# A change to a kernel

A Trainium2 kernel in raw Bass. Each change is traced through the code before it is run; then its result is given, and at the end why.

## The inputs

From the reference program:

~~~python
D_MODEL = 1024
BATCH = 1
SEQ = 256
DEPTH = 1
HEAD_DIM = 64
N_MOBA_HEADS = 6
N_DIL_HEADS = 6
N_MEM_HEADS = 4
N_MEM = 256
MOBA_BLOCK = 256
MOBA_TOPK = 3
MOBA_QCHUNK = 128
DIL_PATTERNS = ((128, 1), (512, 4), (2048, 16))
DIL_BLOCK = 128
D_FF = 2816
CONV_WIDTH = 3
ROPE_THETA = 10000.0
EPS = 1e-6
N_BRANCHES = 3
MOBA_W = N_MOBA_HEADS * HEAD_DIM
DIL_W = N_DIL_HEADS * HEAD_DIM
MEM_W = N_MEM_HEADS * HEAD_DIM
IN_COLS = 3 * MOBA_W + 3 * DIL_W + MEM_W + N_BRANCHES * D_MODEL
DEPTH_2 = 2
D_MIX = D_MODEL
ATT_HEADS = 8
ATT_HD = 64
D_ATT = ATT_HEADS * ATT_HD
D_CONV = 256
CONV_GROUPS = 4
CONV_K = 31
D_RNN = 256
RNN_BLOCKS = 4
RNN_BD = D_RNN // RNN_BLOCKS
RNN_CONV_K = 4
RG_C = 8.0
Q_BLOCK = 128
Q0, Q1 = 0, D_ATT
K0, K1 = Q1, Q1 + D_ATT
V0, V1 = K1, K1 + D_ATT
F0, F1 = V1, V1 + ATT_HEADS
C0, C1 = F1, F1 + 2 * D_CONV
R0, R1 = C1, C1 + D_RNN
G0, G1 = R1, R1 + D_RNN
N_IN = G1
PEER_HEADS = 8
N_KEYS = 128
N_EXPERTS = N_KEYS * N_KEYS
D_KEY = 256
TOPK = 16
def setup_inputs(seed=0):
    out = dict(first_inputs(seed))
    for name, value in second_inputs(seed + 1).items():
        if name != "x":
            out[name + "_2"] = value
    return out
def setup_inputs(seed=0):
    import zlib
    import numpy as np
    out = dict(_drawn_inputs(seed))
    spreads = {}
    factors = {'mix_norm_g': 4.765,
     'mem_norm_g': 8.0,
     'moba_q_norm_g': 8.0,
     'moba_k_norm_g': 8.0,
     'dil_q_norm_g': 8.0,
     'dil_k_norm_g': 8.0,
     'mem_q_norm_g': 8.0,
     'mem_k_norm_g': 8.0,
     'ffn_norm_g': 2.737,
     'ffn_conv_b': 4.315,
     'norm1_g_2': 5.037,
     'conv_dw_b_2': 32.623,
     'conv_ln_g_2': 53.928,
     'conv_ln_b_2': 58.96,
     'rg_conv_b_2': 3.269,
     'rg_b_r_2': 39.494,
     'rg_b_i_2': 34.232,
     'norm2_g_2': 39.928,
     'final_g_2': 35.173}
    for name, (base, spread) in spreads.items():
        noise = np.random.default_rng([zlib.crc32(name.encode()), seed]).standard_normal(out[name].shape)
        drawn = base * np.exp(spread * noise) if base else spread * noise
        out[name] = __import__('jax').numpy.asarray(drawn.astype(out[name].dtype))
    for name, factor in factors.items():
        out[name] = (out[name] * factor).astype(out[name].dtype)
    return out
~~~

## The kernel

This version passes the check below. Parts that the changes do not touch are left out, as marked.

~~~python
from contextlib import ExitStack
import numpy as np
import concourse.bass as bass
from concourse import mybir
ALU = mybir.AluOpType
ACT = mybir.ActivationFunctionType
AX = mybir.AxisListType.X
F32 = mybir.dt.float32
I32 = mybir.dt.int32
U32 = mybir.dt.uint32
P = 128
EPS = 1e-6
# ... lines 13 to 18 left out
SLOT = 4096
NSLOT = 3
PAIR = 2048
# ... lines 22 to 27 left out
L_DW, L_DB, L_G, L_B, L_RW, L_RB, L_BR, L_BI, L_LAM, L_BF, L_END = 0, 62, 64, 66, 68, 76, 78, 80, 82, 84, 85
V_END = V_L + 2 * L_END
B_HEAD, B_N2, B_FIN, B_END = 0, 384, 384 + 2048, 384 + 3072
S_QKV, S_GATE, S_MEM, S_BRANCH, S_OUT, S_UP, S_DOWN, S_MIX, S_END = 0, 5, 11, 12, 15, 17, 28, 34, 56
# ... lines 32 to 34 left out
        self.key = key
# ... lines 36 to 41 left out
    def sem(self, name):
        if name not in self.sems:
            self.sems[name] = self.make(name)
        return self.sems[name]
    def up(self, name, *key):
        if self.by_name:
            return self.name(name, *key)
        n = self.counts[name] = self.counts.get(name, 0) + 1
        assert self.values.setdefault((name, key), n) == n, (name, key)
        return self.sem(name), 1
    def at(self, name, *key):
        if self.by_name:
            return self.name(name, *key)
        return self.sem(name), self.values.get((name, key), 1)
class Steps:
    def __init__(self, sem):
        self.sem, self.n = sem, 0
    def up(self):
        self.n += 1
        return self.sem, 1
    def now(self):
        return self.sem, self.n
# ... lines 64 to 66 left out
    def wait_ge(self, sem, value):
        if isinstance(sem, Name):
            self.eng.wait_ge(sem, value)
        elif self.seen.get(id(sem), 0) < value:
            self.eng.wait_ge(sem, value)
            self.seen[id(sem)] = value
# ... lines 73 to 89 left out
    def wait_ge(self, sem, value):
        if isinstance(sem, Name):
            self.way.append(("wait", sem.key))
        return self
    def then_inc(self, sem, value):
        if isinstance(sem, Name):
            self.way.append(("signal", sem.key))
        return self
# ... lines 98 to 101 left out
    def activation(self, out, src, func, **k):
        own = func not in (ACT.Copy, ACT.Identity, ACT.Square)
        return self.run(0.22 + 0.00073 * wide(src) + 0.19 * ("accum_out" in k), (ACT.Exp if func == ACT.Tanh else func) if own else None)
# ... lines 105 to 114 left out
class Room:
    def __init__(self, order, S, T, O, scr, hT, tmp):
        self.bank, self.S, self.T, self.O = order, S, T, O
        self.scr, self.hT, self.tmp = scr, hT, tmp
        self.tmps = [tmp[:, 512 * i:512 * i + 512] for i in range(6)]
def weave(main, filler):
    while True:
        try:
            next(main)
        except StopIteration as end:
            result = end.value
            break
        yield
        next(filler, None)
        yield
    for _ in filler:
        yield
    return result
class Unit:
    def __init__(self, group, col, nk, mask, counts, q, k, v, bias=None):
        self.group, self.col, self.nk, self.mask, self.counts = group, col, nk, mask, counts
# ... lines 136 to 144 left out
def program(nc, T, out):
    ctx = ExitStack()
    with ctx:
        def sb(name, cols, dt=F32):
            return ctx.enter_context(nc.sbuf_tensor(name, [P, cols], dt))
        sig = Signals(lambda name: ctx.enter_context(nc.semaphore(name)))
        up, at = sig.up, sig.at
# ... lines 152 to 158 left out
        hT = sb("hT", 2048)
# ... lines 160 to 164 left out
        arena = sb("arena", 4 * PAIR)
# ... lines 166 to 168 left out
        scr = sb("scr", 2816)
        keep = sb("keep", 2630)
        mixs = sb("mixs", 1024)
        tmp = sb("tmp", 3072)
        junk = sb("junk", 1024)
        cs = sb("cs", 2 * 128)
        sm = sb("sm", 1024)
# ... lines 176 to 180 left out
        psum = ctx.enter_context(nc.psum_tensor("psum", [P, 4096], F32))
        def bank(i):
            return psum[:, 512 * i:512 * i + 512]
# ... lines 184 to 189 left out
        x3 = x[:, :].rearrange("p (t d) -> p t d", t=2)
        k1T = kv1[:, 0:2048].rearrange("p (b t) -> p b t", b=8)
        v1 = kv1[:, 2048:4096].rearrange("p (t d) -> p t d", t=2)
# ... lines 193 to 196 left out
        mem3 = osb[:, :].rearrange("p (t d) -> p t d", t=2)
# ... lines 198 to 213 left out
        ef = junk[:, 512:768].rearrange("p (a h k) -> p a h k", a=2, h=8)
        gate = [sm[:, 384 + 128 * t:512 + 128 * t] for t in range(2)]
# ... lines 216 to 222 stand in the diff
            if i < 4:
                return arena[:, PAIR * i:PAIR * i + PAIR]
# ... lines 225 to 233 left out
        two = [300]
        def place(n):
            return n % 3 if n < two[0] else (two[0] + 1 + (n - two[0]) % 2) % 3
        def before(n):
            return n - 3 if n < two[0] else n - 2
        def filled(n):
            return sum(place(m) == place(n) for m in range(n + 1))
# ... lines 241 to 252 stand in the diff
            return [(0, 768, raw[:, 0:768]), (768, 384, v1[:, t, 0:384]), (1152, 768, raw[:, 768:1536]),
                    (1920, 384, v1[:, t, 384:768]), (2304, 256, raw[:, 1536:1792])]
# ... lines 255 to 274 left out
        def hT_tile(s):
            return room[s].hT[:, 0:1024].rearrange("p (k t) -> p k t", k=8)
        def hT_edge(s):
            return room[s].hT[:, 0:1040].rearrange("p (k t) -> p k t", k=8)
        def block_units(s, t):
            q1, units = qT1(s), []
            for g, (n, p0, vc, mask, counts) in enumerate(((3, 0, 0, mcau, None), (3, 3, 384, mdil, cdil), (2, 6, 768, None, None))):
                for j in range(n):
                    nk = 128 if t == 0 and mask is not None else 256
# ... lines 284 to 289 left out
        def mixer_units(s, t):
            scr_, nk = room[s].scr, 128 * (t + 1)
            qT = scr_[:, 1024:1536].rearrange("p (b t) -> p b t", b=4)
            Lh = scr_[0:104, 1536:2048].rearrange("p (h t) -> p h t", h=4)
            return grouped([Unit(
                0, 128 * j, nk, mcau, None,
                q=lambda h, j=j: qT[64 * h:64 * h + 64, j, :],
                k=lambda h, j=j: kT[64 * h:64 * h + 64, j, 0:nk],
                v=lambda h, c, j=j: v23[:, c, 128 * j + 64 * h:128 * j + 64 * h + 64],
# ... lines 299 to 305 stand in the diff
            return mx[:, i % 2, :], mx[:, 2 + i % 2, :]
# ... lines 307 to 327 left out
        def make_plan():
# ... lines 329 to 389 left out
                left = sum(left_of[e, s][at_step[e, s]] for s in (("B1", "M01"), ("M01", "Q01", "M10"), ("M10", "Q10", "M11"))[tile] for e in ENGINES)
# ... lines 391 to 452 left out
                        way += [("wait", ("down_mm", m)) for m in tensor[-4:-3]]
# ... lines 454 to 517 left out
            while True:
# ... lines 519 to 527 left out
                if going[e] is None:
# ... lines 529 to 538 left out
                    _, _, what = min(soon, key=lambda c: c[1])
                    plan[e].append(what)
                    going[e] = what[1], list(way_of(e, *what, now))
                if not go_on(e):
# ... lines 543 to 549 stand in the diff
            bank_free = {i: None for i in range(8)}
            def wait_bank(b):
                if bank_free[b] is not None:
                    w.wait_ge(*bank_free[b])
            def take(s):
# ... lines 555 to 558 left out
                else:
                    w.wait_ge(sig.sem("slab%d" % place(n)), 32 * filled(n))
                return slot(n), n
# ... lines 562 to 571 stand in the diff
                        ins.then_inc(*up(name, *key))
                    if k % 2:
                        yield 1
                consumed[n] = (name, *key)
            def feature_tile(s, b, hT_, name, *key):
# ... lines 577 to 579 left out
                for i in range(4):
                    for k in range(8):
                        ins = pe.matmul(bank(b)[:, 128 * i:128 * i + 128], wk[:, k, 128 * i:128 * i + 128], hT_[:, k, :],
                                        start=(k == 0), stop=(k == 7))
                    if i == 3:
                        ins.then_inc(*up(name, *key))
                    yield 1
                consumed[n] = (name, *key)
            def turn_tile(s, src, banks, turned, after, *key):
                for h in range(2):
                    b = banks[h]
                    w.wait_ge(*after)
                    wait_bank(b)
                    for i in range(4):
                        ins = pe.transpose(bank(b)[:, 128 * i:128 * i + 128], src[:, 128 * (4 * h + i):128 * (4 * h + i) + 128], ident)
                        if i == 3:
                            ins.then_inc(*up("turn", s, *key, h))
                    bank_free[b] = at(turned, s, *key, h)
                    yield
                yield
            def attention(s, units, ready):
# ... lines 601 to 616 stand in the diff
                    if u.counts is not None:
                        w.wait_ge(*at("att_counted", s, i, 1))
                    else:
                        w.wait_ge(*at("att_exp", s, i, 1))
                    wait_bank(b)
                    blocks = [e3[:, h, 128 * c:128 * c + 128] for h in range(2) for c in range(u.nk // 128)]
                    for j, block in enumerate(blocks):
                        ins = pe.transpose(bank(b)[:, 128 * j:128 * j + 128], block, ident)
                    ins.then_inc(*up("att_turn", s, i))
# ... lines 626 to 657 left out
            def block(t):
                s = "B%d" % t
                r = room[s]
                b_, scr_, hTt, hTe = r.bank, r.scr, hT_tile(s), hT_edge(s)
                raw, oT = scr_[:, 0:1792], qT1(s)
                act = scr_[:, 0:2816].rearrange("p (f t) -> p f t", f=22)
                begin(s)
                yield
# ... lines 666 to 672 stand in the diff
                    bank_free[b_[c % 2]] = at("qkv_out", t, c, sum(1 for _ in pieces(s, t, c)) - 1)
# ... lines 674 to 680 stand in the diff
                    for u in range(2):
                        b = b_[2 + u]
                        wait_bank(b)
                        for k in range(8):
                            ins = pe.matmul(bank(b), memT[:, k, 128 * u:128 * u + 128], wk[:, k, :], start=(k == 0), stop=(k == 7))
                        ins.then_inc(*up("mem_kv", u))
# ... lines 687 to 697 stand in the diff
                    yield
                    for _ in segments(s, t):
                        yield
                    w.wait_ge(*at("normed", t))
                    for i, (blocks, _) in enumerate(query_key_groups(s, t)):
                        b = b_[i % 2]
                        wait_bank(b)
                        for j, c in enumerate(blocks):
                            ins = pe.transpose(bank(b)[:, 128 * j:128 * j + 128], raw[:, 128 * c:128 * c + 128], ident)
                        ins.then_inc(*up("qk_turn", t, i))
                        bank_free[b] = at("qk_out", t, i)
                        yield
                    if t == 0:
                        b = b_[0]
                        wait_bank(b)
                        for i, (j, u) in enumerate(((0, 0), (0, 1), (1, 0), (1, 1))):
                            ins = pe.transpose(bank(b)[:, 128 * i:128 * i + 128], mem_k[:, u, 128 * j:128 * j + 128], ident)
# ... lines 715 to 724 stand in the diff
                        for h in range(2):
                            yield from token_tile(s, b_[h], hTt, "gates", t, 2 * br + h)
                            bank_free[b_[h]] = at("gates_out", t, 2 * br + h)
# ... lines 728 to 733 stand in the diff
                        for k in range(kb):
                            ins = pe.matmul(bank(b), oT[:, k0 + k, :], wk[:, k, 512 * h:512 * h + 512], start=(k == 0), stop=(k == kb - 1))
                        ins.then_inc(*up("branch", t, br, h))
# ... lines 737 to 747 left out
                yield from turn_tile(s, scr_[:, 1024:2048], b_[6:8], "turned_v", at("scaled", s, "f"), "f")
# ... lines 749 to 766 left out
                for c in range(6):
# ... lines 768 to 770 left out
                    for k in range(kb):
                        f = 4 * c + k
                        w.wait_ge(*at("ffn_act", t, f))
                        for h in range(2):
# ... lines 775 to 777 left out
                            ins = pe.matmul(bank(b), act[:, f, :], wk[:, k, 512 * h:512 * h + 512], start=(f == 0), stop=(f == 21))
                        if k == kb - 1:
                            ins.then_inc(*up("ffn_down", t, c))
                        yield 1
# ... lines 782 to 787 stand in the diff
                b_, scr_, tmp_ = r.bank, r.scr, r.tmp
                hTt = hT_tile(s)
                mixT = r.hT[:, 1024:2048].rearrange("p (k t) -> p k t", k=8)
# ... lines 791 to 795 left out
                yield from turn_tile(s, scr_[:, 0:1024], b_[6:8], "turned_v", at("scaled", s, "h"), "h")
                w.wait_ge(*at("turned_v", s, "h", 1))
# ... lines 798 to 883 left out
            def down(n):
# ... lines 885 to 888 left out
                for h in range(2):
# ... lines 890 to 892 left out
                    ins = pe.matmul(bank(b), diags_of(n), pair(slot_of[n])[:, 1024 + 512 * h:1536 + 512 * h], start=(k == 0), stop=(k == 127))
                ins.then_inc(*up("down_mm", n))
                if k == 127:
                    for h in range(2):
                        bank_free[ADD[h]] = at("peer_x", n // 128, h)
# ... lines 898 to 904 stand in the diff
            if measured:
                return measure(stage, pe)
# ... lines 907 to 912 left out
        def scalar_program(act, measured=False):
            w = Waits(act)
            def square(s, scratch, src, key, *after):
                t = int(s[-1])
                for done in after:
                    w.wait_ge(*done)
# ... lines 919 to 922 left out
            def rms_tile(s, scratch, key, *after):
                t = int(s[-1])
                square(s, scratch, x3[:, t, :], key, *after)
                yield
                root(s, key, sm[:, 641 + 3 * t:642 + 3 * t])
                yield
            def turn_tile(s, key, banks, dst):
                for h in range(2):
                    if dst is not None:
                        w.wait_ge(*at("turn", s, key, h))
                        act.activation(dst[:, 4 * h:4 * h + 4, :], four(banks[h]), ACT.Copy).then_inc(*up("turned_a", s, key, h))
                    yield
                yield
# ... lines 936 to 978 left out
            def block(t):
                s = "B%d" % t
                r = room[s]
                b_, scr_, hTt = r.bank, r.scr, hT_tile(s)
                begin(s)
                yield from rms_tile(s, scr_[:, 0:1024], "h", (sig.sem("l_x%d" % t), 16))
                yield
                yield from turn_tile(s, "h", b_[6:8], None)
                for c in range(5):
# ... lines 988 to 1002 stand in the diff
                        yield from turn_tile(s, "m%d" % u, b_[6:8], None)
# ... lines 1004 to 1019 stand in the diff
                    nh = 36 if t == 0 else 28
                    root(s, "heads", sm[:, 920:920 + nh])
                    yield
                    for _ in segments(s, t):
                        yield
                    for i, (blocks, dst) in enumerate(query_key_groups(s, t)):
                        n = len(blocks)
                        w.wait_ge(*at("qk_turn", t, i))
                        act.activation(dst, bank(b_[i % 2])[:, 0:128 * n].rearrange("p (b t) -> p b t", b=n),
                                       ACT.Copy).then_inc(*up("qk_out", t, i))
                        yield
                    if t == 0:
# ... lines 1032 to 1041 stand in the diff
                        for h in range(2):
                            for _ in range(4):
                                yield
# ... lines 1045 to 1051 stand in the diff
                for _ in range(8):
                    yield
                yield from rms_tile(s, scr_[:, 1024:2048], "f", at("wout_x", s, 1))
                yield
                yield from turn_tile(s, "f", b_[6:8], None)
                for f in range(22):
# ... lines 1058 to 1061 left out
                    if f < 4:
                        w.wait_ge(*at("merged", t, 1))
                    else:
                        w.wait_ge(*at("ffn_act", t, f - 4))
                    for gv in range(2):
                        j = f + 22 * gv
                        act.activation(u[:, 128 * gv:128 * gv + 128], b[:, 256 * gv + 2:256 * gv + 130], ACT.Identity,
                                       bias=vecs[:, V_CB + j:V_CB + j + 1],
                                       scale=vecs[:, V_CW + 3 * j + 2:V_CW + 3 * j + 3]).then_inc(*up("ffn_tap", t, f, gv))
                    yield
# ... lines 1072 to 1077 stand in the diff
                lv = V_L + L_END * l
                tok = slice(128 * t, 128 * t + 128)
                r = room[s]
                b_, scr_, tmp_, hTt = r.bank, r.scr, r.tmp, hT_tile(s)
# ... lines 1082 to 1102 left out
                act.activation(qT, four(b_[0]), ACT.Copy).then_inc(*up("q_out", s))
                yield
                w.wait_ge(*at("k", s))
                act.activation(kT[:, :, tok], four(b_[1]), ACT.Copy).then_inc(*up("k_out", s))
                yield
                w.wait_ge(*at("v", s))
                act.activation(v23[:, t, :], bank(b_[2]), ACT.Copy).then_inc(*up("v_out", s))
# ... lines 1110 to 1112 left out
                act.activation(mixT[:, 0:4, :], four(b_[0]), ACT.Copy).then_inc(*up("o_out", s))
# ... lines 1114 to 1120 stand in the diff
                yield
                yield from turn_tile(s, "x", b_[6:8], hTt)
                for c in range(4):
# ... lines 1124 to 1127 left out
                    act.activation(qp[:, 4 * c:4 * c + 4, :], four(b_[c]), ACT.Copy).then_inc(*up("qp", s, c))
# ... lines 1129 to 1141 left out
            def recurrence(l, t):
                s = "M%d%d" % (l, t)
                lv = V_L + L_END * l
# ... lines 1145 to 1151 stand in the diff
                    for bl in range(2):
                        c = lv + (L_BR, L_BI)[g] + bl
# ... lines 1154 to 1158 left out
                act.activation(aa, nl, ACT.Exp, scale=-1.0).then_inc(*up("rnn_a", s))
# ... lines 1160 to 1163 left out
            def convolution(l, t):
# ... lines 1165 to 1170 left out
                for bl in range(2):
                    act.activation(mixT[:, 4 + bl, :], yc[:, 128 * bl:128 * bl + 128], ACT.Silu,
                                   bias=vecs[:, lv + L_B + bl:lv + L_B + bl + 1],
                                   scale=vecs[:, lv + L_G + bl:lv + L_G + bl + 1]).then_inc(*up("conv_out", s, bl))
            def weigh(n):
# ... lines 1176 to 1181 left out
                act.activation(wn, wn, ACT.Copy, scale=gate[t][:, k:k + 1]).then_inc(*up("weight", n))
# ... lines 1183 to 1188 left out
                act.activation(diags_of(n), ident, ACT.Copy, scale=wn).then_inc(*up("diag", n))
            def finish(t):
# ... lines 1191 to 1197 stand in the diff
            stage.update({"C%d%d" % o: convolution(*o) for o in ORDER})
            if measured:
                return measure(stage, act)
# ... lines 1201 to 1205 left out
        def vector_program(v, measured=False):
            w = Waits(v)
            own = Steps(sig.sem("v_step"))
# ... lines 1209 to 1215 stand in the diff
                v.tensor_tensor(t_, t_, ms, ALU.mult).then_inc(*own.up())
# ... lines 1217 to 1224 stand in the diff
                w.wait_ge(*at("sum_sq", s, key))
# ... lines 1226 to 1232 stand in the diff
                    if gain is not None:
                        g_ = gain[:, 4 * h:4 * h + 4].unsqueeze(2).to_broadcast([P, 4, 128])
                        w.wait_ge(*at("turn", s, key, h))
                        w.wait_ge(sig.sem("l_v"), 16)
                        v.tensor_tensor(dst[:, 4 * h:4 * h + 4, :], four(banks[h]), g_, ALU.mult).then_inc(*up("turned_v", s, key, h))
                    yield
                yield
            def attention(s, t, units, out):
                r = room[s]
                for i in range(len(units) + 2):
                    if i < len(units):
                        u = units[i]
                        s3, d3, e3 = score_views(u, r.S[i % len(r.S)], r.tmps[i % 2], r.tmps[2 + i % 2])
# ... lines 1246 to 1257 left out
                            v.tensor_reduce(m2, s3, AX, ALU.max).then_inc(*up("att_top", s, i, 1))
# ... lines 1259 to 1347 left out
            def block(t):
# ... lines 1349 to 1360 stand in the diff
                    if t == 0 and c == 2:
                        ss, ym, tm = sm[:, 8:10], sm[:, 10:12], sm[:, 12:14]
# ... lines 1363 to 1372 stand in the diff
                        yield 1
                    yield
                if t == 0:
                    for u in range(2):
# ... lines 1377 to 1386 stand in the diff
                    hs, hy, ht = (sm[:, 880 + 40 * i:880 + 40 * i + nh] for i in range(3))
                    sq = [r.tmp[:, 384 * i:384 * i + 384] for i in range(8)]
                    squared = {}
                    w.wait_ge(*at("qkv_out", t, 4, sum(1 for _ in pieces(s, t, 4)) - 1))
                    for i, (u, v3, n, place, g) in enumerate(segs):
                        q3 = sq[i % 2][:, 0:64 * n].rearrange("p (h d) -> p h d", h=n)
                        if g == 5:
                            w.wait_ge(*at("mem_out", 1, 1))
# ... lines 1395 to 1428 left out
                    v.nop().then_inc(*up("normed", t))
# ... lines 1430 to 1439 stand in the diff
                for br in range(3):
                    if t:
                        for _ in range(8):
                            yield 1
                    for h in range(2):
# ... lines 1445 to 1447 left out
                        w.wait_ge(*at("branch", t, br, h))
                        w.wait_ge(*at("gates_out", t, 2 * br + h))
                        if br == 0:
                            v.tensor_tensor(m, b, gt, ALU.mult).then_inc(*up("branch_out", t, br, h))
# ... lines 1452 to 1458 left out
                                v.tensor_tensor(m, m, gt, ALU.add).then_inc(*up("merged", t, h))
# ... lines 1460 to 1467 left out
                v.tensor_scalar(xs2, x3[:, t, :], y, None, ALU.mult).then_inc(*up("scaled", s, "f"))
# ... lines 1469 to 1603 left out
                v.tensor_scalar(xs, x3[:, t, :], y, None, ALU.mult).then_inc(*up("scaled", s, "h"))
# ... lines 1605 to 1793 left out
            def finish(t):
                s, y = "F%d" % t, row_y[t]
                w.wait_ge(*at("xn", 1, 1))
                r_ = yield from rms_tile(s, "y")
                w.wait_ge(*own.now())
# ... lines 1799 to 1805 stand in the diff
            stage.update({"C%d%d" % o: convolution(*o) for o in ORDER})
# ... lines 1807 to 1837 left out
        def load_program(sp):
            w = Waits(sp)
            count = [0]
            def slab(i, width=SLOT):
                n = count[0]
                count[0] += 1
                if n >= 3:
                    w.wait_ge(*at(*consumed.get(before(n), ("ffn_down", 1, 5))))
                for c in (slice(0, width // 2), slice(width // 2, width)):
                    sp.dma_start(slot(n)[:, c], T["slabs"][i][:, c]).then_inc(sig.sem("slab%d" % place(n)), 16)
# ... lines 1848 to 1861 left out
            def block(t):
                def branch(br):
                    slab(S_BRANCH + br, (3072, 3072, 2048)[br])
                for c in range(5):
                    slab(S_QKV + c)
                    if t == 0 and c == 1:
                        sp.dma_start(posi[:, :], T["pos"]).then_inc(sig.sem("l_p"), 16)
                        sp.dma_start(rows[:, :], T["rows"][:, 0:384]).then_inc(sig.sem("l_r"), 16)
                        sp.dma_start(mem3, T["mem"].rearrange("(t p) d -> p t d", p=P)).then_inc(sig.sem("l_m"), 16)
                    if t == 0 and c == 2:
                        sp.dma_start(x3[:, 1, :], x_in[:, 1, :]).then_inc(sig.sem("l_x1"), 16)
                    yield
# ... lines 1874 to 1882 stand in the diff
                            small(0)
                        yield
                else:
                    for br in range(3):
                        for c in range(2):
                            slab(S_GATE + 2 * br + c)
                            yield
                        branch(br)
                        yield
                for c in range(2):
                    slab(S_OUT + c)
                    yield
                for c in range(11):
                    slab(S_UP + c)
                    yield
# ... lines 1898 to 1903 stand in the diff
                    if (l, t, c) == (1, 0, 0):
                        small(1)
                    yield
# ... lines 1907 to 1913 stand in the diff
            w.wait_ge(*at("xn", 1, 1))
            sp.dma_start(rowg[:, :], T["rows"][:, B_FIN:B_FIN + 1024]).then_inc(sig.sem("l_row"), 16)
            o3 = out.rearrange("(t p) d -> p t d", p=P)
            for t in range(2):
                w.wait_ge(*at("y", t))
                sp.dma_start(o3[:, t, :], row_y[t]).then_inc(sig.sem("l_out"), 16)
            w.wait_ge(sig.sem("l_out"), 32)
            sp.nop()
        slot_of, landed, landed_at = {}, {}, {}
        sig.by_name = True
        for e, engine in zip(ENGINES, (tensor_program, vector_program, scalar_program)):
            ways[e] = engine(Meter(), True)
        sig.by_name = False
# ... lines 1927 to 1930 left out
        for engine in (vector_program, tensor_program, scalar_program, gather_program, load_program):
# ... lines 1932 to 1958 left out
    for at, m in ((K_MC, np.where(causal, 0.0, NEG)), (K_MD, np.where(counts > 0, 0.0, NEG)), (K_CD, counts)):
# ... lines 1960 to 1964 left out
        at = 64 * (h % 2) + h
        c[at + 32, K_SEL + h // 2] = 8.0
        c[at, K_SEL + 5 + h // 2] = 1.0
    for at in (0, 64):
# ... lines 1969 to 1983 left out
        for at in (0, 32, 64, 96):
# ... lines 1985 to 1996 left out
    row = np.concatenate([a[n][0] for n in ("moba_q_norm_g", "moba_k_norm_g", "dil_q_norm_g", "dil_k_norm_g",
                                            "mem_q_norm_g", "mem_k_norm_g")]
                         + [a["norm2_g_2"][0], a["norm2_g_2"][1], a["final_g_2"]])
# ... lines 2000 to 2015 left out
        up = a["w_ffn_up"][0]
        wide(S_UP + c, np.concatenate([up[:, 256 * c:256 * c + 256], up[:, 2816 + 256 * c:3072 + 256 * c]], axis=1))
    wide(S_MEM, a["w_mem_kv"][0])
    for br, n in enumerate(("moba", "dil", "mem")):
# ... lines 2020 to 2048 left out
~~~

## The check

Each version is built for the chip and then run in the instruction-level simulator with its race detector on. The run must end, and the outputs must be finite and agree with the reference within bounds. A version can fail by a data race, a semaphore race, a deadlock, NaN or inf, wrong values, a read of memory that it has not written, or a refusal by the build. The simulator fills memory that was never written with NaN and refuses most reads of bytes that still belong to an earlier tile.

## Change 1, to the kernel above

~~~diff
--- before.py
+++ after.py
@@ -216,7 +216,7 @@
         cs4 = cs[:, :].rearrange("p (t c f) -> p t c f", t=2, c=4)
         gates = arena[:, 0:3072].rearrange("p (b d) -> p b d", b=3)
         mem_k = arena[:, 3072:3584].rearrange("p (t d) -> p t d", t=2)
-        mem_s = arena[:, 4096:6144].rearrange("p (t d) -> p t d", t=2)
+        mem_q = arena[:, 4096:6144].rearrange("p (t d) -> p t d", t=2)
         memT = arena[:, 6144:8192].rearrange("p (k t) -> p k t", k=8)
         den = sm[:, 800:864].rearrange("p (t h) -> p t h", t=2)
         def pair(i):
@@ -241,12 +241,12 @@
         def slot(n):
             return ring[:, place(n) * SLOT:(place(n) + 1) * SLOT]
         room = {
-            "B0": Room(range(8), (0, 6), (2,), (4,), scr, hT, tmp),
-            "M00": Room((0, 1, 2, 3, 0, 1, 2, 3), (0,), (2,), (3,), arena[:, 0:2816], arena[:, 3072:5120], arena[:, 5120:8192]),
-            "B1": Room((4, 5, 6, 7, 4, 5, 6, 7), (4,), (6,), (7,), scr, hT, tmp),
+            "B0": Room(range(8), (0, 1), (2, 6), (4, 7), scr, hT, tmp),
+            "M00": Room((0, 1, 2, 3, 0, 1, 2, 3), (0, 1), (2,), (3,), arena[:, 0:2816], arena[:, 3072:5120], arena[:, 5120:8192]),
+            "B1": Room((4, 5, 6, 7, 4, 5, 6, 7), (4, 5), (6,), (7,), scr, hT, tmp),
         }
         for m in ("M01", "M10", "M11"):
-            room[m] = Room((4, 5, 1, 3, 4, 5, 6, 7), (4, 6), (1,), (3,), scr, hT, tmp)
+            room[m] = Room((4, 5, 1, 3, 4, 5, 6, 7), (4, 6), (1, 5), (3,), scr, hT, tmp)
         BEFORE = {"B0": (None, None), "M00": (0, None), "B1": (0, None), "M01": (1, "M00"), "M10": (1, "M01"), "M11": (1, "M10")}
         def places(s, t):
             raw = room[s].scr[:, 0:1792]
@@ -299,7 +299,7 @@
                 bias=lambda h, j=j: (Lh[64 * h:64 * h + 40, j, :], R[64 * h:64 * h + 40, 0:nk])) for j in range(4)])
         def score_views(u, n, sm_, e_):
             nk = u.nk
-            s3 = psum[:, 512 * n:512 * n + 1024].rearrange("p (h k) -> p h k", h=2)[:, :, 0:nk]
+            s3 = bank(n).rearrange("p (h k) -> p h k", h=2)[:, :, 0:nk]
             return (s3, sm_.rearrange("p (h k) -> p h k", h=2)[:, :, 0:nk], e_.rearrange("p (h k) -> p h k", h=2)[:, :, 0:nk])
         def tops_of(t, i):
             mx = sm[:, 864 + 8 * t:872 + 8 * t].rearrange("p (a h) -> p a h", a=4)
@@ -543,7 +543,7 @@
                     asleep.add(e)
             assert all(at_step[e, s] == len(ways[e][s]) for e in ENGINES for s in STAGES)
             assert len(gathers) == 512 and not landed and not waiting["PE"] and not waiting["DVE"]
-        STAGES = ("B0", "M00", "R00", "C00", "B1", "Q00", "M01", "R01", "C01", "Q01", "M10", "R10", "C10", "Q10",
+        STAGES = ("B0", "G0", "M00", "R00", "C00", "B1", "Q00", "M01", "R01", "C01", "Q01", "M10", "R10", "C10", "Q10",
                   "M11", "R11", "C11", "Q11", "F0", "F1")
         def tensor_program(pe, measured=False):
             w = Waits(pe)
@@ -562,10 +562,13 @@
             taken = []
             def eight(ap):
                 return ap[:, :].rearrange("p (k n) -> p k n", k=8)
-            def token_tile(s, b, hT_, name, *key):
+            def token_tile(s, b, hT_, name, *key, after=None):
                 weights, n = take(s)
                 wk = eight(weights)
-                wait_bank(b)
+                if after is None:
+                    wait_bank(b)
+                else:
+                    w.wait_ge(*after)
                 for k in range(8):
                     ins = pe.matmul(bank(b), hT_[:, k, :], wk[:, k, :], start=(k == 0), stop=(k == 7))
                     if k == 7:
@@ -601,16 +604,16 @@
                 r = room[s]
                 def scores(i):
                     u, n = units[i], r.S[i % len(r.S)]
-                    s3 = psum[:, 512 * n:512 * n + 1024].rearrange("p (h k) -> p h k", h=2)[:, :, 0:u.nk]
+                    s3 = bank(n).rearrange("p (h k) -> p h k", h=2)[:, :, 0:u.nk]
                     for done in ready:
                         w.wait_ge(*done)
+                    wait_bank(n)
                     for h in range(2):
-                        wait_bank(n + h)
                         ins = pe.matmul(s3[:, h, :], u.q(h), u.k(h), start=True, stop=u.bias is None)
                         if u.bias is not None:
                             ins = pe.matmul(s3[:, h, :], *u.bias(h), start=False, stop=True)
                     ins.then_inc(*up("att_scores", s, i))
-                    bank_free[n] = bank_free[n + 1] = at("att_top", s, i, 1) if u.mask is not None else at("att_exp", s, i, 1)
+                    bank_free[n] = at("att_top", s, i, 1) if u.mask is not None else at("att_exp", s, i, 1)
                 def weights(i):
                     u, b = units[i], r.T[i % len(r.T)]
                     e3 = r.tmps[2 + i % 2].rearrange("p (h k) -> p h k", h=2)
@@ -666,7 +669,7 @@
                 yield
                 yield
                 w.wait_ge(sig.sem("l_c"), 16)
-                yield from turn_tile(s, scr_[:, 0:1024], b_[6:8], "turned_v", at("scaled", s, "h"), "h")
+                yield from turn_tile(s, x3[:, t, :], b_[6:8], "turned_v", (sig.sem("l_x%d" % t), 16), "h")
                 w.wait_ge(*at("turned_v", s, "h", 1))
                 for c in range(5):
                     yield from token_tile(s, b_[c % 2], hTt, "qkv", t, c)
@@ -674,7 +677,7 @@
                     yield
                 if t == 0:
                     for u in range(2):
-                        yield from turn_tile(s, mem_s[:, u, :], b_[6:8], "turned_v", at("mem_scaled", 1), "m%d" % u)
+                        yield from turn_tile(s, mem3[:, u, :], b_[6:8], "turned_v", (sig.sem("l_m"), 16), "m%d" % u)
                     weights, n = take(s)
                     wk = eight(weights)
                     w.wait_ge(*at("turned_v", s, "m1", 1))
@@ -687,11 +690,6 @@
                         bank_free[b] = at("mem_out", u, 1)
                         yield
                     consumed[n] = ("mem_kv", 1)
-                def gate_chunks():
-                    for c in range(6):
-                        b = (b_[5], b_[3])[c % 2]
-                        yield from token_tile(s, b, hTt, "gates", t, c)
-                        bank_free[b] = at("gates_out", t, c)
                 def heads():
                     for _ in segments(s, t):
                         yield
@@ -715,10 +713,7 @@
                         ins.then_inc(*up("qk_turn", t, 4))
                         bank_free[b] = at("qk_out", t, 4)
                     yield from attention(s, block_units(s, t), [at("qk_out", t, 4 if t == 0 else 3)])
-                if t == 0:
-                    yield from weave(heads(), gate_chunks())
-                else:
-                    yield from heads()
+                yield from heads()
                 yield from turn_tile(s, scr_[:, 0:1024], b_[6:8], "turned_a", at("att_out", s, 2), "o")
                 for br, (kb, k0) in enumerate(((3, 0), (3, 3), (2, 6))):
                     if t:
@@ -728,6 +723,8 @@
                     weights, n = take(s)
                     wk = weights[:, 0:kb * 1024].rearrange("p (k n) -> p k n", k=kb)
                     w.wait_ge(*at("turned_a", s, "o", 1))
+                    if t == 0:
+                        w.wait_ge(*at("gates_out", t, 5))
                     for h in range(2):
                         b = b_[2 + h]
                         wait_bank(b)
@@ -782,6 +779,12 @@
                     consumed[n] = ("ffn_down", t, c)
                 for h in range(2):
                     bank_free[b_[6 + h]] = at("ffn_x", t, h)
+            def first_gates():
+                b_, hTt = room["B0"].bank, hT_tile("B0")
+                w.wait_ge(*at("turned_v", "B0", "h", 1))
+                for c in range(6):
+                    after = at("gates_out", 0, c - 2) if c > 1 else at("mem_out", 1, 1) if c else at("turned_v", "B0", "h", 1)
+                    yield from token_tile("G0", (b_[5], b_[3])[c % 2], hTt, "gates", 0, c, after=after)
             def mixer(l, t):
                 s = "M%d%d" % (l, t)
                 r = room[s]
@@ -898,7 +901,7 @@
             def finish(t):
                 yield
                 yield
-            stage = {"B0": block(0), "B1": block(1), "F0": finish(0), "F1": finish(1)}
+            stage = {"B0": block(0), "G0": first_gates(), "B1": block(1), "F0": finish(0), "F1": finish(1)}
             stage.update({"M%d%d" % o: mixer(*o) for o in ORDER})
             stage.update({c + "%d%d" % o: nothing() for o in ORDER for c in "RQ"})
             stage.update({"C%d%d" % o: convolution(*o) for o in ORDER})
@@ -988,15 +991,16 @@
                     if t == 0 and c == 2:
                         w.wait_ge(sig.sem("l_m"), 16)
                         for u in range(2):
-                            act.activation(mem_s[:, u, :], mem3[:, u, :], ACT.Square, accum_out=sm[:, 8 + u:9 + u]).then_inc(*up("mem_sq", u))
+                            act.activation(mem_q[:, u, :], mem3[:, u, :], ACT.Square, accum_out=sm[:, 8 + u:9 + u]).then_inc(*up("mem_sq", u))
                         root(s, "mem", sm[:, 10:12])
                     if t == 0 and c == 3:
                         rotary()
                     for _ in range(4):
                         yield
                     w.wait_ge(*at("qkv", t, c))
+                    w.wait_ge(*at("rms", s))
                     for i, (d, of) in enumerate(pieces(s, t, c)):
-                        act.activation(d, bank(b_[c % 2])[:, of], ACT.Copy).then_inc(*up("qkv_out", t, c, i))
+                        act.activation(d, bank(b_[c % 2])[:, of], ACT.Copy, scale=sm[:, 641 + 3 * t:642 + 3 * t]).then_inc(*up("qkv_out", t, c, i))
                     yield
                 if t == 0:
                     for u in range(2):
@@ -1004,16 +1008,10 @@
                     for u in range(2):
                         b = bank(b_[2 + u])
                         w.wait_ge(*at("mem_kv", u))
-                        act.activation(mem_k[:, u, :], b[:, 0:256], ACT.Copy).then_inc(*up("mem_out", u, 0))
-                        act.activation(v1[:, u, 768:1024], b[:, 256:512], ACT.Copy).then_inc(*up("mem_out", u, 1))
-                        yield
-                def gate_chunks():
-                    for c in range(6):
-                        for _ in range(4):
-                            yield
-                        w.wait_ge(*at("gates", t, c))
-                        act.activation(gates[:, c // 2, 512 * (c % 2):512 * (c % 2) + 512], bank((b_[5], b_[3])[c % 2]),
-                                       ACT.Sigmoid).then_inc(*up("gates_out", t, c))
+                        w.wait_ge(*at("rms", "mem"))
+                        act.activation(mem_k[:, u, :], b[:, 0:256], ACT.Copy, scale=sm[:, 10 + u:11 + u]).then_inc(*up("mem_out", u, 0))
+                        act.activation(v1[:, u, 768:1024], b[:, 256:512], ACT.Copy, scale=sm[:, 10 + u:11 + u]).then_inc(*up("mem_out", u, 1))
+                        yield
                 def heads():
                     for _ in segments(s, t):
                         yield
@@ -1032,10 +1030,7 @@
                         w.wait_ge(*at("qk_turn", t, 4))
                         act.activation(k1T[:, 6:8, :].rearrange("p b t -> p (b t)"), bank(b_[0]), ACT.Copy).then_inc(*up("qk_out", t, 4))
                     yield from attention(s, t, block_units(s, t), at("normed", t))
-                if t == 0:
-                    yield from weave(heads(), gate_chunks())
-                else:
-                    yield from heads()
+                yield from heads()
                 yield from turn_tile(s, "o", b_[6:8], qT1(s))
                 for br in range(3):
                     if t:
@@ -1045,7 +1040,8 @@
                             w.wait_ge(*at("gates", t, 2 * br + h))
                             if br == 2:
                                 w.wait_ge(*at("branch_out", t, 0, h))
-                            act.activation(r.tmps[2 * (br % 2) + h], bank(b_[h]), ACT.Sigmoid).then_inc(*up("gates_out", t, 2 * br + h))
+                            act.activation(r.tmps[2 * (br % 2) + h], bank(b_[h]), ACT.Sigmoid,
+                                           scale=sm[:, 641 + 3 * t:642 + 3 * t]).then_inc(*up("gates_out", t, 2 * br + h))
                     for h in range(2):
                         yield
                 yield from turn_tile(s, "m", b_[6:8], hTt)
@@ -1072,6 +1068,14 @@
                     w.wait_ge(*at("ffn_conv", t, f, 0))
                     act.activation(u[:, 0:128], u[:, 0:128], ACT.Silu).then_inc(*up("ffn_silu", t, f))
                 for _ in range(22):
+                    yield
+            def first_gates():
+                b_ = room["B0"].bank
+                for c in range(6):
+                    w.wait_ge(*at("gates", 0, c))
+                    w.wait_ge(*at("rms", "B0"))
+                    act.activation(gates[:, c // 2, 512 * (c % 2):512 * (c % 2) + 512], bank((b_[5], b_[3])[c % 2]), ACT.Sigmoid,
+                                   scale=sm[:, 641:642]).then_inc(*up("gates_out", 0, c))
                     yield
             def mixer(l, t):
                 s = "M%d%d" % (l, t)
@@ -1114,7 +1118,7 @@
                 yield
                 before = [at("wout_x", s, 1)]
                 if l == 0:
-                    before.append(at("mem_scaled", 1))
+                    before.append(at("turned_v", "B0", "m1", 1))
                 else:
                     before.append(at("dot", 128 * t + 127))
                 yield from rms_tile(s, row_y[t], "x", *before)
@@ -1145,7 +1149,7 @@
                 nl, ii, aa, tt = (row_y[t][:, 256 * i:256 * i + 256] for i in range(4))
                 w.wait_ge(*at("rnn_gates", s))
                 if l == 0:
-                    w.wait_ge(*at("mem_scaled", 1))
+                    w.wait_ge(*at("turned_v", "B0", "m1", 1))
                 else:
                     w.wait_ge(*at("dot", 128 * t + 127))
                 for g in range(2):
@@ -1191,7 +1195,7 @@
                 s = "F%d" % t
                 yield from rms_tile(s, row_y[t], "y", at("peer_x", 2 + t, 1), at("dot", 256 + 128 * t + 127))
             held_diag = {}
-            stage = {"B0": block(0), "B1": block(1), "F0": finish(0), "F1": finish(1)}
+            stage = {"B0": block(0), "G0": first_gates(), "B1": block(1), "F0": finish(0), "F1": finish(1)}
             stage.update({"M%d%d" % o: mixer(*o) for o in ORDER})
             stage.update({"R%d%d" % o: recurrence(*o) for o in ORDER})
             stage.update({"Q%d%d" % o: rest(*o) for o in ORDER})
@@ -1209,7 +1213,7 @@
             def inv_root(s, key, ms, y, t_):
                 w.wait_ge(*own.now())
                 v.reciprocal(y, ms).then_inc(*up("recip", s, key))
-            def newton(s, key, ms, y, t_):
+            def newton(s, key, ms, y, t_, *done):
                 w.wait_ge(*at("root", s, key))
                 v.tensor_tensor(t_, y, y, ALU.mult).then_inc(*own.up())
                 w.wait_ge(*own.now())
@@ -1217,8 +1221,8 @@
                 w.wait_ge(*own.now())
                 v.tensor_scalar(t_, t_, -0.5, 1.5, ALU.mult, ALU.add).then_inc(*own.up())
                 w.wait_ge(*own.now())
-                v.tensor_tensor(y, y, t_, ALU.mult).then_inc(*own.up())
-            def rms_tile(s, key):
+                v.tensor_tensor(y, y, t_, ALU.mult).then_inc(*(up(*done) if done else own.up()))
+            def rms_tile(s, key, *done):
                 t = int(s[-1])
                 ss, y, t_ = (sm[:, 640 + 3 * t + i:641 + 3 * t + i] for i in range(3))
                 yield
@@ -1226,7 +1230,7 @@
                 v.tensor_scalar(ss, ss, 1.0 / 1024, EPS, ALU.mult, ALU.add).then_inc(*own.up())
                 inv_root(s, key, ss, y, t_)
                 yield
-                newton(s, key, ss, y, t_)
+                newton(s, key, ss, y, t_, *done)
                 return y
             def turn_tile(s, key, gain, banks, dst):
                 for h in range(2):
@@ -1349,12 +1353,10 @@
                 s = "B%d" % t
                 r = room[s]
                 b_, scr_, hTt, hTe = r.bank, r.scr, hT_tile(s), hT_edge(s)
-                xs, merged, xs2 = scr_[:, 0:1024], scr_[:, 0:1024], scr_[:, 1024:2048]
+                merged, xs2 = scr_[:, 0:1024], scr_[:, 1024:2048]
                 act = scr_[:, 0:2816].rearrange("p (f t) -> p f t", f=22)
                 begin(s)
-                y = yield from rms_tile(s, "h")
-                w.wait_ge(*own.now())
-                v.tensor_scalar(xs, x3[:, t, :], y, None, ALU.mult).then_inc(*up("scaled", s, "h"))
+                yield from rms_tile(s, "h", "rms", s)
                 yield
                 yield from turn_tile(s, "h", vecs[:, V_MIX:V_MIX + 8], b_[6:8], hTt)
                 for c in range(5):
@@ -1363,10 +1365,7 @@
                         w.wait_ge(*at("mem_sq", 1))
                         v.tensor_scalar(ss, ss, 1.0 / 1024, EPS, ALU.mult, ALU.add).then_inc(*own.up())
                         inv_root(s, "mem", ss, ym, tm)
-                        newton(s, "mem", ss, ym, tm)
-                        w.wait_ge(*own.now())
-                        for u in range(2):
-                            v.tensor_scalar(mem_s[:, u, :], mem3[:, u, :], ym[:, u:u + 1], None, ALU.mult).then_inc(*up("mem_scaled", u))
+                        newton(s, "mem", ss, ym, tm, "rms", "mem")
                     if t == 0 and c == 3:
                         rotary()
                     for _ in range(4):
@@ -1377,10 +1376,6 @@
                         yield from turn_tile(s, "m%d" % u, vecs[:, V_MEM:V_MEM + 8], b_[6:8], memT[:, :, 128 * u:128 * u + 128])
                     for u in range(2):
                         yield
-                def gate_chunks():
-                    for c in range(6):
-                        for _ in range(4):
-                            yield 1
                 def heads():
                     segs = segments(s, t)
                     nh = 36 if t == 0 else 28
@@ -1430,10 +1425,8 @@
                     for _ in query_key_groups(s, t):
                         yield
                     yield from attention(s, t, block_units(s, t), scr_)
-                if t == 0:
-                    yield from weave(heads(), gate_chunks())
-                else:
-                    yield from heads()
+                yield from heads()
+                if t:
                     w.wait_ge(*at("att_values", s, len(block_units(s, t)) - 1))
                 v.nop().then_inc(*up("att_over", t))
                 yield from turn_tile(s, "o", None, b_[6:8], None)
@@ -1799,7 +1792,7 @@
                 w.wait_ge(sig.sem("l_row"), 48)
                 v.scalar_tensor_tensor(y, x3[:, t, :], r_, rowg[:, :], ALU.mult, ALU.mult).then_inc(*up("y", t))
             last = [-1]
-            stage = {"B0": block(0), "B1": block(1), "F0": finish(0), "F1": finish(1)}
+            stage = {"B0": block(0), "G0": iter(()), "B1": block(1), "F0": finish(0), "F1": finish(1)}
             stage.update({"M%d%d" % o: mixer(*o) for o in ORDER})
             stage.update({"R%d%d" % o: recurrence(*o) for o in ORDER})
             stage.update({"Q%d%d" % o: rest(*o) for o in ORDER})
@@ -1874,9 +1867,6 @@
                 if t == 0:
                     slab(S_MEM)
                     yield
-                    for c in range(6):
-                        slab(S_GATE + c)
-                        yield
                     for br in range(3):
                         branch(br)
                         if br == 2:
@@ -1898,6 +1888,10 @@
                 for c in range(6):
                     slab(S_DOWN + c, 1024 * min(4, 22 - 4 * c))
                     yield
+            def first_gates():
+                for c in range(6):
+                    slab(S_GATE + c)
+                    yield
             def mixer(l, t):
                 for c in (3, 4, 0, 1, 2, 5, 6, 7, 8, 9, 10):
                     slab(S_MIX + 11 * l + c)
@@ -1907,7 +1901,7 @@
             sp.dma_start(x3[:, 0, :], x_in[:, 0, :]).then_inc(sig.sem("l_x0"), 16)
             sp.dma_start(const[:, :], T["const"]).then_inc(sig.sem("l_c"), 16)
             sp.dma_start(vecs[:, :], T["vecs"]).then_inc(sig.sem("l_v"), 16)
-            stage = {"B0": block(0), "B1": block(1)}
+            stage = {"B0": block(0), "G0": first_gates(), "B1": block(1)}
             stage.update({"M%d%d" % o: mixer(*o) for o in ORDER})
             for s in takes:
                 next(stage[s])
~~~

### Trace

1. Hunks in order.
- `mem_s` becomes `mem_q`, same bytes (arena 4096:6144).
- Rooms: scores use single banks (B0 0,1; M00 0,1; B1 4,5; M01 and later 4,6). T becomes (2,6) in B0 and (1,5) in later mixers; O is (4,7) in B0.
- `score_views` and `scores`: both heads of a unit lie in `bank(n)`, with one wait and one `bank_free`.
- STAGES gains "G0"; `token_tile` gains `after`.
- PE turns raw `x3` and `mem3`. The `gate_chunks` weave goes, `first_gates` comes in (banks 5 and 3), and branch t=0 waits `gates_out` 5.
- Scalar: `scale=` on qkv, mem_kv and gates; new waits on `rms`; `mem_scaled` waits become `turned_v`.
- Vector: `newton` signals `rms`; the scaling of `xs` and `mem_s` goes.
- Loader: the gate slabs move to stage G0.

2. Is the folded norm the same arithmetic? `pe.matmul(bank(b), hT_[:, k, :], wk[:, k, :])` puts tokens on output partitions. A [P,1] scale per partition on evacuation therefore multiplies each token by its own 1/rms, and the feature gain is still applied in vector `turn_tile`. For memory, `mem_kv` u puts 128 memory rows on partitions and uses `sm[:, 10 + u:11 + u]`, the u-th column of `ym`. The values agree. `ACT.Copy` with an AP scale already occurs in `act.activation(wn, wn, ACT.Copy, scale=gate[t][:, k:k + 1])`, and the Trainium skill's ScalarE page allows per-partition scale pointers.

3. Is `sm[:, 641 + 3 * t]` ready, and does it stay? Its last write is newton's final multiply, which carries `up("rms", "B0")`; `w.wait_ge(*at("rms", s))` stands before the copies, and G0 waits `at("rms", "B0")`. The next overwrite for t=0 is the "f" norm, after `wout_x`. That follows `merged`, and vector waits `gates_out` for all six chunks before it. B1 uses column 644, M00 column 641, so their overlap does no harm. For memory, `newton(..., "rms", "mem")` signals the write of columns 10:12 and scalar waits `at("rms", "mem")`. Closed by those waits.

4. Do raw transposes read arrived data? `x3[:, t, :]` waits `l_x0` or `l_x1` at 16, each raised by one DMA. `mem3` waits `l_m` at 16, also a single DMA. The square's scratch in scr 0:1024 is later written by `qkv_out` on the same ScalarE, but `rms` passes through vector's `sum_sq` wait, so the square has completed.

5. Which waits vanished with `mem_scaled`? The l=0 mixer writes `row_y[t]`, whose definition is left out; it plausibly aliases `mem3`. Readers of `mem3` are the scalar squares (vector waits `mem_sq` 1) and the PE turns m0 and m1. `turned_v` "B0","m1",1 is vector's read of the last turned half, so both have ended. `mem_q` has no reader; `mem_sq` 1 is met in vector before the mem turns, hence before later B0 work.

6. Gate banks. c=0: bank 5 after `turned_v` h; printed B0 users so far are 0,1 (qkv), 6,7 (turns) and 2,3 (memory). c=1: bank 3 after `mem_out` (1,1), the second read of u=1's bank. c=2: bank 5 after `gates_out` 0. c=5: bank 3 after `gates_out` 3. B0 attention uses 0,1,2,6,4,7, so 3 and 5 are untouched. The branch writes `b_[2 + h]`, bank 3 at h=1, after `gates_out` 5, which is the sixth and last sigmoid on ScalarE. Closed by that added line.

7. `hT` under G0: the next overwrite is the "m" turn, after `merged`, hence after all gates. The loader yields one slab per `next(stage[s])`, six for six takes under "G0". The planner's choice of order is left out, so whether it can place c=1 ahead of `mem_kv` stays unread; its waits are recorded by Name, including `after`.

8. Score bank capacity: 2 heads x 256 fp32 = 512 = one bank. With nk=128 the columns are 0:128 and 256:384. Bits: head 0 `start=True`, then its bias `start=False` completes the group; head 1 `start=True` clears bits in the whole bank, but head 0 adds nothing more. The sums are sound in program order.

9. Are the two heads' writes ordered against each other in the array? Head 0 reads `qT[64 * h:64 * h + 64, j, :]` at partitions 0:64 and head 1 at 64:128, so they are different row tiles of K=64. The bias operands `Lh[64 * h:64 * h + 40, j, :]` keep the same split. Before, `psum[:, 512 * n:512 * n + 1024]` with h=2 gave head h its own bank, n+h. Now `bank(n).rearrange("p (h k) -> p h k", h=2)` puts columns 0:256 and 256:512 in one bank, across all four quadrants since M=128.

10. Does queue order close this? The Trainium skill's PSUM page says different row tiles may not access one bank at the same time, that software must synchronize them, and that two such TensorE writes of one tiling mode in one bank x quadrant raise `PSUM_COLLISION`, at four or more columns per matmul. Its tensor engine page says matmuls at different row groups run concurrently, starting about 4 ns apart. In-order completion does not separate their writes. Unit 0 of M00: head 0 streams nk=128 columns into bank 0 at 0:128, its bias follows, and head 1 enters on rows 64:128, writing 256:384 of bank 0. Between them stands no wait: `wait_bank(n)` was moved above the loop, and the only increment follows head 1. Nothing printed orders them.

11. Other rooms: B1's S (4,5), T 6, O 7 are distinct; M01 S (4,6), T (1,5), O 3 are distinct. `weights` calls `wait_bank(b)`. The O waits are left out.

12. Weighing: the norm folding, gate stage and memory waits close. The shared score bank is the one open fault, met at every attention unit built like the mixer's. If the checker holds TensorE row tiles to the bank rule, a PSUM bank conflict is the expected first failure; if it treats matmuls as strictly sequential, the values come out right and the version passes. The forecast leans narrowly to the bank conflict.

Verdict before the run: it fails with a data race (chance of passing: 47 in 100).

### Result

The version failed with a data race.

~~~text
PsumBankConflict: PSUM bank conflict (core 0): PE WRITE(psum) and the earlier PE WRITE(psum) both use PSUM bank 0, partitions 0-31, and nothing orders them: the earlier instruction is PE instruction #127 and engine PE is only synchronized with PE instructions through #126. PSUM collision: two Tensor Engine matmuls from different row tiles (stationary operands at SBUF partitions 0 and 64, tiling mode 64x128) write the same PSUM bank quadrant (partitions 0-127 and 0-127) without ordering. The PE array runs different row tiles of one tiling mode concurrently; on trn2 this is NRT error 1004 (PSUM_COLLISION) at 4 or more fp32 columns per matmul and silently wrong sums at 1-2 columns.
Prior Instruction I-9673 :  PE Matmult wait:S[qk_out]>=5 out=[dt.float32@psum_set:[[4096, 128], [1, 128]]] in=[dt.float32@kv1_set:[[4096, 64], [1, 128]], dt.float32@scr_set+1792:[[2816, 64], [1, 128]]] start_tensor_calc=True stop_tensor_calc=True tile_size=(64, 128) tile_position=(0, 0) 
Current Instruction I-9674 :  PE Matmult out=[dt.float32@psum_set+256:[[4096, 128], [1, 128]]] in=[dt.float32@kv1_set+262144:[[4096, 64], [1, 128]], dt.float32@scr_set+182016:[[2816, 64], [1, 128]]] start_tensor_calc=True stop_tensor_calc=True tile_size=(64, 128) tile_position=(64, 0)  update:S[att_scores]++1
~~~

## Trying a fix

Steps 9 and 10 found it: I-9673 (PE #127, row 0, columns 0:128) and I-9674 (row 64, start 256) are a unit's two heads in bank 0, here B0's, reading `kv1`. All units share `scores`; head 1 needs a wait on head 0's completion, which preserves single-bank scores.

~~~diff
--- before.py
+++ after.py
@@ -548,4 +548,5 @@
         def tensor_program(pe, measured=False):
             w = Waits(pe)
+            apart = Steps(sig.sem("pe_apart"))
             bank_free = {i: None for i in range(8)}
             def wait_bank(b):
@@ -610,7 +611,11 @@
                     wait_bank(n)
                     for h in range(2):
+                        if h == 1:
+                            w.wait_ge(*apart.now())
                         ins = pe.matmul(s3[:, h, :], u.q(h), u.k(h), start=True, stop=u.bias is None)
                         if u.bias is not None:
                             ins = pe.matmul(s3[:, h, :], *u.bias(h), start=False, stop=True)
+                        if h == 0:
+                            ins.then_inc(*apart.up())
                     ins.then_inc(*up("att_scores", s, i))
                     bank_free[n] = at("att_top", s, i, 1) if u.mask is not None else at("att_exp", s, i, 1)
~~~

Head 0's last matmul, bias included, raises `pe_apart`; head 1 waits for that count. The next raise follows that wait in PE order, so the count cannot race, and the signal precedes its wait, so it cannot block. The planner's meter ignores semaphores that are not a `Name`. One semaphore is added. The remaining risk is a hidden fault in left-out users of the new T and O banks; passing is likely. Chance of passing: 84 in 100.

The patched version passed the check.

The pass confirms that a completion wait between a unit's heads removes the reported conflict; the patched version was not run on a chip. It is a cure: `apart.up()` rides on head 0's last matmul, so head 1 starts after that write. What it gives up is the overlap of the two heads in the array. One bank per unit and the G0 stage stay. Giving each head its own bank again would also keep the two writes apart, but it would take back the single-bank scores.

## Why change 1 failed

The PSUM page of the Trainium skill gives the deciding rule: different row tiles of one tiling mode may not write one bank × quadrant unordered, and TensorE queue order does not supply that order. The old `psum[:, 512 * n:512 * n + 1024]` protected these lines by giving each head its own bank, n and n + 1. A chip would be harmed too: the page measured a collision error at this width.

The trace in hindsight. The forecast was right, and steps 9 and 10 decided it. Step 10 worked its example on M00, with a bias matmul between the heads; the reported pair is in B0, where head 0's matmul has stop set and head 1 follows directly. The block units' operands are left out, so step 12, which speaks of units built like the mixer's, left open whether they are; the message shows that the reported B0 unit is split over row tiles in the same way. The result also settles step 12's doubt whether the checker holds row tiles to the bank rule. Step 7 left the planner's ordering unread; the patched version passed with G0 unchanged, so it raised no failure there.

To carry over. When a change packs outputs of matmuls from different row tiles of one tiling mode, such as stationary operands at partitions 0 and 64, into one PSUM bank × quadrant, look for a completion semaphore wait or an explicit drain between them; TensorE program order alone does not keep their writes apart.
